# A change to a kernel

A Trainium2 kernel in Tile. Each change is traced through the code before it is run; then its result is given, and at the end why.

## The inputs

From the reference program:

~~~python
D_MODEL = 1024
BATCH = 1
SEQ = 256
DEPTH = 2
MEM_LEN = 256
EPS = 1e-6
D_FF = 2816
CONV_WIDTH = 3
CONV_CH = D_MODEL // 2
SWA_HEADS = 8
SWA_KV_HEADS = 2
SWA_HEAD_DIM = 64
WINDOW = 128
MOBA_HEADS = 8
MOBA_KV_HEADS = 4
MOBA_HEAD_DIM = D_MODEL // MOBA_HEADS
MOBA_BLOCK = 256
MOBA_TOPK = 3
MOBA_Q_CHUNK = 16
REL_BUCKETS = 32
REL_MAX_DIST = 128
REL_HEADS = SWA_HEADS
XA_HEADS = 4
XA_HEAD_DIM = 128
XA_W = XA_HEADS * XA_HEAD_DIM
N_EVEN = (DEPTH + 1) // 2
N_ODD = DEPTH // 2
SWA_Q_W = SWA_HEADS * SWA_HEAD_DIM
SWA_KV_W = SWA_KV_HEADS * SWA_HEAD_DIM
EVEN_IN = 3 * CONV_CH + SWA_Q_W + 2 * SWA_KV_W
EVEN_MIX = CONV_CH + SWA_Q_W
MOBA_Q_W = MOBA_HEADS * MOBA_HEAD_DIM
MOBA_KV_W = MOBA_KV_HEADS * MOBA_HEAD_DIM
ODD_IN = MOBA_Q_W + 2 * MOBA_KV_W
kernel_name = 'hybrid_shortconv_swa_moba_macaron'
_drawn_inputs = setup_inputs
def setup_inputs(seed: int = 0) -> dict:
    key = jax.random.key(seed)
    ks = jax.random.split(key, 32)
    f32 = jnp.float32
    def w(k, shape, fan_in):
        return jax.random.normal(k, shape, f32) * fan_in ** -0.5
    def gain(k, shape):
        return 1.0 + 0.02 * jax.random.normal(k, shape, f32)
    return {
        'x': jax.random.normal(ks[0], (BATCH, SEQ, D_MODEL), f32),
        'mem': jax.random.normal(ks[1], (BATCH, MEM_LEN, D_MODEL), f32),
        'ffn1_norm': gain(ks[2], (DEPTH, D_MODEL)),
        'ffn1_w_gate': w(ks[3], (DEPTH, D_MODEL, D_FF), D_MODEL),
        'ffn1_w_up': w(ks[4], (DEPTH, D_MODEL, D_FF), D_MODEL),
        'ffn1_w_down': w(ks[5], (DEPTH, D_FF, D_MODEL), D_FF),
        'mix_norm': gain(ks[6], (DEPTH, D_MODEL)),
        'ev_w_in': w(ks[7], (N_EVEN, D_MODEL, EVEN_IN), D_MODEL),
        'ev_conv_w': w(ks[8], (N_EVEN, CONV_WIDTH, CONV_CH), CONV_WIDTH),
        'ev_sinks': 0.5 * jax.random.normal(ks[9], (N_EVEN, SWA_HEADS), f32),
        'ev_w_out': w(ks[10], (N_EVEN, EVEN_MIX, D_MODEL), EVEN_MIX),
        'od_w_in': w(ks[11], (N_ODD, D_MODEL, ODD_IN), D_MODEL),
        'od_w_out': w(ks[12], (N_ODD, MOBA_Q_W, D_MODEL), MOBA_Q_W),
        'rel_bias': 0.2 * jax.random.normal(ks[13], (REL_BUCKETS, REL_HEADS), f32),
        'xa_norm': gain(ks[14], (DEPTH, D_MODEL)),
        'xa_w_q': w(ks[15], (DEPTH, D_MODEL, XA_W), D_MODEL),
        'xa_w_kv': w(ks[16], (DEPTH, D_MODEL, 2 * XA_W), D_MODEL),
        'xa_w_o': w(ks[17], (DEPTH, XA_W, D_MODEL), XA_W),
        'mem_norm': gain(ks[18], (D_MODEL,)),
        'ffn2_norm': gain(ks[19], (DEPTH, D_MODEL)),
        'ffn2_w_gate': w(ks[20], (DEPTH, D_MODEL, D_FF), D_MODEL),
        'ffn2_w_up': w(ks[21], (DEPTH, D_MODEL, D_FF), D_MODEL),
        'ffn2_w_down': w(ks[22], (DEPTH, D_FF, D_MODEL), D_FF),
        'final_norm': gain(ks[23], (D_MODEL,)),
    }
def setup_inputs(seed=0):
    import zlib
    import numpy as np
    out = dict(_drawn_inputs(seed))
    spreads = {}
    factors = {'ffn1_norm': 4.157,
     'ev_sinks': 5.402,
     'xa_norm': 8.0,
     'mem_norm': 8.0,
     'ffn2_norm': 6.158,
     'final_norm': 2.901}
    for name, (base, spread) in spreads.items():
        noise = np.random.default_rng([zlib.crc32(name.encode()), seed]).standard_normal(out[name].shape)
        drawn = base * np.exp(spread * noise) if base else spread * noise
        out[name] = __import__('jax').numpy.asarray(drawn.astype(out[name].dtype))
    for name, factor in factors.items():
        out[name] = (out[name] * factor).astype(out[name].dtype)
    return out
~~~

## The kernel

This version passes the check below.

~~~python
import heapq
import math
from collections import deque
from contextlib import ExitStack
from itertools import chain
import numpy as np
import concourse.bacc as bacc
import concourse.bass as bass
import concourse.tile as tile
from concourse import mybir
from concourse.bass_utils import run_bass_kernel_spmd
from concourse.masks import make_identity
F32 = mybir.dt.float32
F32R = mybir.dt.float32r
AF = mybir.ActivationFunctionType
ALU = mybir.AluOpType
AX = mybir.AxisListType
PSUM = bass.MemoryType.PSUM
DRAM = bass.MemoryType.DRAM
P = 128
D = 1024
KT = D // P
S = 256
FF = 2816
FT = FF // P
DEPTH = 2
EPS = 1e-6
NEG = -1e30
BUCKETS = 32
MAX_DIST = 128
WINDOW = 128
BLK = 8
CHUNK = 16
NTILES = 4 * (2 * KT * FT + FT * KT) + KT * 18 + KT * KT + KT * 16 + KT * KT + 2 * (KT * 12 + 4 * KT)
NORMS = ["ffn1_norm", "mix_norm", "xa_norm", "ffn2_norm"]
VCOL = {(n, l): (i * DEPTH + l) * KT for i, n in enumerate(NORMS) for l in range(DEPTH)}
VCOL["mem_norm"] = len(NORMS) * DEPTH * KT
VCOL["conv"] = VCOL["mem_norm"] + KT
NVEC = VCOL["conv"] + 3 * 4
class Stream:
    AHEAD_BLOCKS = 4
    AHEAD_CHUNKS = 3
    BUFS = 5
    def __init__(self, nc, pool, src):
        self.nc, self.pool, self.src = nc, pool, src
        self.order = []
        self.raw, self.split = {}, {}
        self.n_loaded = self.n_split = 0
        self.due = deque()
        self.n_due = 0
    def load(self, cuts=(0, CHUNK)):
        c = self.n_loaded
        t = self.raw[c] = self.pool.tile([P, CHUNK * P], F32, name="raw", bufs=4)
        self.n_loaded += 1
        for i, j in zip(cuts, cuts[1:]):
            self.nc.sync.dma_start(t[:, i * P:j * P], self.src[c][:, i * P:j * P])
            yield
    def _load_to(self, n):
        while self.n_loaded < min(n, NTILES // CHUNK):
            for _ in self.load():
                pass
    def _due_to(self, n):
        while self.n_due < min(n, NTILES // BLK):
            self.due.append(self.n_due)
            self.n_due += 1
    def fill(self, cuts=(0, BLK)):
        if not self.due:
            return
        b = self.due.popleft()
        c, o = divmod(b * BLK, CHUNK)
        self._load_to(c + 1)
        raw = self.raw[c][:, o * P:(o + BLK) * P]
        hi = self.pool.tile([P, BLK * P], F32R, name="whi", bufs=self.BUFS)
        lo = self.pool.tile([P, BLK * P], F32R, name="wlo", bufs=self.BUFS)
        for i, j in zip(cuts, cuts[1:]):
            at = slice(i * P, j * P)
            self.nc.scalar.activation(hi[:, at], raw[:, at], AF.Copy)
            self.nc.vector.tensor_tensor(lo[:, at], raw[:, at], hi[:, at].bitcast(F32), op=ALU.subtract)
        self.split[b] = (hi, lo)
        self.split.pop(b - self.BUFS, None)
        self.n_split = b + 1
    def flush(self):
        while self.due:
            self.fill()
    def take(self, name, layer, row, col, n=1):
        i = len(self.order)
        for k in range(n):
            self.order.append((name, layer, row, col + k * P))
        b, o = divmod(i, BLK)
        assert o + n <= BLK
        self._load_to(b * BLK // CHUNK + 1 + self.AHEAD_CHUNKS)
        self._due_to(b + 1 + self.AHEAD_BLOCKS)
        while self.n_split <= b:
            self.fill()
        hi, lo = self.split[b]
        return hi[:, o * P:(o + n) * P], lo[:, o * P:(o + n) * P]
class Order:
    def __init__(self):
        self.t = 0.0
        self.tasks = []
        self.n = 0
    def after(self, delay, fn, cost):
        heapq.heappush(self.tasks, (self.t + delay, self.n, fn, cost))
        self.n += 1
    def run(self, fillers):
        fillers = deque(fillers)
        while self.tasks or fillers:
            if self.tasks and self.tasks[0][0] <= self.t:
                self._task()
                continue
            ready = fillers[0][0]() if fillers else math.inf
            if ready <= self.t or (fillers and not self.tasks):
                _, fn, cost = fillers.popleft()
                self.t = max(self.t, ready if ready < math.inf else self.t)
                self.t += cost
                fn()
            elif self.tasks and self.tasks[0][0] <= ready:
                self.t = self.tasks[0][0]
                self._task()
            else:
                self.t = ready
    def _task(self):
        _, _, fn, cost = heapq.heappop(self.tasks)
        self.t += cost
        fn()
def always():
    return 0.0
def build(nc, tc, ctx, a):
    consts = ctx.enter_context(tc.tile_pool(name="consts", bufs=1))
    wpool = ctx.enter_context(tc.tile_pool(name="wpool", bufs=1))
    act = ctx.enter_context(tc.tile_pool(name="act", bufs=1))
    psum = ctx.enter_context(tc.tile_pool(name="psum", bufs=1, space=PSUM))
    dram = ctx.enter_context(tc.tile_pool(name="dram", bufs=1, space=DRAM))
    def acc_tile():
        return psum.tile([P, 512], F32, name="acc", bufs=4)
    def sc_tile():
        return psum.tile([P, 512], F32, name="sc", bufs=2)
    def tr_tile():
        return psum.tile([P, 512], F32, name="tr", bufs=2)
    def w1():
        return act.tile([P, S], F32, name="w1", bufs=8)
    def w2():
        return act.tile([P, 512], F32, name="w2", bufs=6)
    x = consts.tile([P, KT, S], F32, name="x")
    vecs = consts.tile([P, NVEC], F32, name="vecs")
    ws = Stream(nc, wpool, a["w"])
    nc.sync.dma_start(vecs, a["vecs"])
    pieces = chain(ws.load((0, 6, CHUNK)), ws.load((0, 8, CHUNK)))
    for k, n in ((0, 1), (1, 2), (3, 2), (5, 3)):
        nc.sync.dma_start(x[:, k:k + n], a["xT"][:, k:k + n])
        next(pieces)
    ws._load_to(ws.AHEAD_CHUNKS)
    ident = consts.tile([P, P], F32, name="ident")
    make_identity(nc, ident)
    ones = consts.tile([P, 1], F32, name="ones")
    nc.gpsimd.memset(ones, 1.0)
    mhalf = consts.tile([P, 2], F32, name="mhalf")
    nc.gpsimd.memset(mhalf, -0.5)
    pe = Order()
    def col(key, k):
        c = VCOL[key] + k
        return vecs[:, c:c + 1]
    class Normed:
        pass
    def new_normed(key, name, n_bufs, keep=False):
        n = Normed()
        n.key = key
        n.x = [None] * KT
        n.name, n.n_bufs = name, n_bufs
        n.acc = None
        n.ready = False
        n.waiting = []
        n.keep = keep
        return n
    def normed_tile(n, k, src):
        g = col(n.key, k)
        n.x[k] = x2 = act.tile([P, 2 * S], F32R, name=n.name, bufs=n.n_bufs)
        nc.scalar.activation(x2[:, :S], src, AF.Copy, scale=g)
        nc.vector.scalar_tensor_tensor(x2[:, S:], src, g, x2[:, :S].bitcast(F32), op0=ALU.mult, op1=ALU.subtract)
        if not n.ready:
            squares(n, k, src)
    def squares(n, k, src):
        if k == 0:
            n.acc = act.tile([P, S], F32, name="sqacc", bufs=2)
            nc.gpsimd.tensor_tensor(n.acc, src, src, op=ALU.mult)
            return
        sq = act.tile([P, S], F32, name="sq", bufs=2)
        if k < KT - 1:
            nc.gpsimd.tensor_tensor(sq, src, src, op=ALU.mult)
            nc.gpsimd.tensor_tensor(n.acc, n.acc, sq, op=ALU.add)
        else:
            nc.scalar.activation(sq, src, AF.Square)
            nc.vector.tensor_tensor(n.acc, n.acc, sq, op=ALU.add)
    def norm_scale(n, delay=2300):
        def sums():
            pt = tr_tile()
            for t in range(2):
                nc.tensor.matmul(pt[:, t:t + 1], n.acc[:, t * P:(t + 1) * P], ones, start=True, stop=True)
            ms = act.tile([P, 2], F32, name="ms", bufs=2)
            nc.vector.tensor_scalar(ms, pt[:, :2], 1.0 / D, EPS, op0=ALU.mult, op1=ALU.add)
            n.rcol = act.tile([P, 2], F32, name="rcolm" if n.keep else "rcol", bufs=1 if n.keep else 2)
            nc.gpsimd.tensor_tensor(n.rcol, ms, mhalf, op=ALU.pow)
            pe.after(1700, spread, 120)
        def spread():
            pt = tr_tile()
            for t in range(2):
                nc.tensor.transpose(pt[:, t * P:(t + 1) * P], n.rcol[:, t:t + 1].to_broadcast([P, P]), ident)
            n.rbc = act.tile([P, S], F32, name="rbcm" if n.keep else "rbc", bufs=1 if n.keep else 2)
            nc.scalar.activation(n.rbc, pt[:, :S], AF.Copy)
            n.ready = True
            for fn in n.waiting:
                fn()
            n.waiting = []
        pe.after(delay, sums, 250)
    def when_scaled(n, fn):
        if n.ready:
            fn()
        else:
            n.waiting.append(fn)
    def mm(ps, w, x2, start, stop):
        nc.tensor.matmul(ps, w[0], x2, start=start, stop=False)
        nc.tensor.matmul(ps[:, :S], w[1], x2[:, :S], start=False, stop=stop)
    def mm_narrow(ps, w, x2, start, stop):
        nc.tensor.matmul(ps[:, :S], w[0], x2[:, :S], start=start, stop=False)
        nc.tensor.matmul(ps[:, :S], w[0], x2[:, S:], start=False, stop=False)
        nc.tensor.matmul(ps[:, :S], w[1], x2[:, :S], start=False, stop=stop)
    def join(out, ps):
        nc.scalar.activation(out, ps[:, S:], AF.Copy)
        nc.vector.tensor_tensor(out, ps[:, :S], out, op=ALU.add)
        return out
    def group(name, layer, c, n, evac, n_k=KT):
        def go():
            ps = acc_tile()
            for k in range(n_k):
                mm_narrow(ps, ws.take(name, layer, k * P, c), n.x[k], k == 0, k == n_k - 1)
            when_scaled(n, lambda: evac(ps[:, :S]))
        return always, go, n_k * 327
    def group_tok(name, layer, c, n, evac):
        def go():
            ps = [acc_tile() for _ in range(2)]
            for k in range(KT):
                wh, wl = ws.take(name, layer, k * P, c, 4)
                for t in range(2):
                    xh, xl = (n.x[k][:, h * S + t * P:h * S + (t + 1) * P] for h in range(2))
                    nc.tensor.matmul(ps[t], xh, wh, start=k == 0, stop=False)
                    nc.tensor.matmul(ps[t], xh, wl, start=False, stop=False)
                    nc.tensor.matmul(ps[t], xl, wh, start=False, stop=k == KT - 1)
            when_scaled(n, lambda: evac(ps))
        return always, go, KT * 1300
    def add_to_x(j, part, nxt):
        nc.vector.tensor_tensor(x[:, j], part, x[:, j], op=ALU.add)
        normed_tile(nxt, j, x[:, j])
    def split_tile(src):
        x2 = act.tile([P, 2 * S], F32R, name="h", bufs=FT)
        nc.scalar.activation(x2[:, :S], src, AF.Copy)
        nc.vector.tensor_tensor(x2[:, S:], src, x2[:, :S].bitcast(F32), op=ALU.subtract)
        return x2
    def to_tokens(out):
        def go():
            for u in range(2):
                for c in range(2):
                    pt = tr_tile()
                    for k in range(4):
                        nc.tensor.transpose(pt[:, k * P:(k + 1) * P], x[:, 4 * c + k, u * P:(u + 1) * P], ident)
                    nc.scalar.activation(out[:, u, c * 512:(c + 1) * 512], pt, AF.Copy)
        return go
    def ffn(which, layer, n, nxt, first=False, last=False):
        h = [None] * FT
        cur = {}
        def gates():
            for f in range(3):
                cur[f] = acc_tile()
            for k in range(KT):
                for f in range(3):
                    w = ws.take(f"{which}_w_gate", layer, k * P, f * P)
                    mm(cur[f], w, n.x[k], k == 0, k == KT - 1)
            for f in range(3):
                cur[f] = join(w1(), cur[f])
        def gate_up(f, part):
            def go():
                ps = acc_tile()
                w = f"{which}_w_{'up' if part else 'gate'}"
                for k in range(KT):
                    mm(ps, ws.take(w, layer, k * P, f * P), n.x[k], k == 0, k == KT - 1)
                t = join(w1(), ps)
                if part == 0:
                    cur[f] = t
                else:
                    when_scaled(n, lambda: evac(f, cur[f], t))
            return always, go, KT * 327
        def evac(f, g, u):
            nc.vector.tensor_tensor(g, g, n.rbc, op=ALU.mult)
            nc.scalar.activation(g, g, AF.Silu)
            ws.fill()
            nc.vector.tensor_tensor(u, g, u, op=ALU.mult)
            ws.fill()
            h[f] = split_tile(u)
            ws.flush()
        def down(j):
            def go():
                ps = acc_tile()
                for k in range(FT):
                    mm(ps, ws.take(f"{which}_w_down", layer, k * P, j * P), h[k], k == 0, k == FT - 1)
                t = join(w1(), ps)
                nc.vector.scalar_tensor_tensor(t, t, 0.5, n.rbc, op0=ALU.mult, op1=ALU.mult)
                add_to_x(j, t, nxt)
                ws.flush()
            return always, go, FT * 327
        def down_tok():
            ss = act.tile([P, 2, 2], F32, name="ss", bufs=1)
            late = 2 * (ws.BUFS - 1)
            half_r = act.tile([P, 2], F32, name="half_r", bufs=1)
            pe.after(30000, lambda: nc.vector.tensor_scalar(half_r, n.rcol, 0.5, None, op0=ALU.mult), 0)
            pss = {}
            def half(c, t, fs):
                def go():
                    if c not in pss:
                        pss[c] = [acc_tile() if c == 0 else sc_tile() for _ in range(2)]
                    for f in fs:
                        if (f, c) not in got:
                            got[f, c] = ws.take(f"{which}_w_down", layer, f * P, c * 512, 4)
                        wh, wl = got[f, c]
                        for u in t:
                            ps = pss[c][u]
                            hh, hl = (h[f][:, m * S + u * P:m * S + (u + 1) * P] for m in range(2))
                            nc.tensor.matmul(ps, hh, wh, start=f == 0, stop=False)
                            nc.tensor.matmul(ps, hh, wl, start=False, stop=False)
                            nc.tensor.matmul(ps, hl, wh, start=False, stop=f == FT - 1)
                    if fs[-1] == FT - 1:
                        for u in t:
                            evac_tok(c, u, pss[c][u])
                return always, go, len(fs) * len(t) * 654
            got = {}
            def evac_tok(c, u, ps):
                y = xtok[:, u, c * 512:(c + 1) * 512]
                nc.vector.scalar_tensor_tensor(y, ps, half_r[:, u:u + 1], y, op0=ALU.mult, op1=ALU.add)
                nc.scalar.activation(w2(), y, AF.Square, accum_out=ss[:, u, c:c + 1])
                if c == 0:
                    nc.gpsimd.tensor_tensor(y, y, gfin[:, :512], op=ALU.mult)
                    return
                ms = act.tile([P, 1], F32, name="ms", bufs=2)
                nc.vector.tensor_tensor(ms, ss[:, u, 0:1], ss[:, u, 1:2], op=ALU.add)
                nc.vector.tensor_scalar(ms, ms, 1.0 / D, EPS, op0=ALU.mult, op1=ALU.add)
                r = act.tile([P, 1], F32, name="rcol", bufs=2)
                nc.gpsimd.tensor_tensor(r, ms, mhalf[:, 0:1], op=ALU.pow)
                nc.scalar.activation(xtok[:, u, :512], xtok[:, u, :512], AF.Copy, scale=r)
                nc.scalar.dma_start(a["out"][u * P:(u + 1) * P, :512], xtok[:, u, :512])
                nc.vector.scalar_tensor_tensor(y, y, r, gfin[:, 512:], op0=ALU.mult, op1=ALU.mult)
                nc.sync.dma_start(a["out"][u * P:(u + 1) * P, 512:], y)
            both = (0, 1)
            return [half(0, both, range(i, i + 2)) for i in range(0, FT, 2)] \
                + [half(1, both, range(FT - late)), half(1, (0,), range(FT - late, FT)), half(1, (1,), range(FT - late, FT))]
        norm_scale(n)
        ups = [gate_up(f, part) for f in range(FT) for part in range(2)]
        if first:
            ups[:6] = [(always, gates, 3 * KT * 327)] + ups[1:6:2]
        if last:
            xtok = act.tile([P, 2, D], F32, name="bias", bufs=1)
            gfin = act.tile([P, D], F32, name="kT", bufs=2)
            src = a["final_norm"]
            nc.sync.dma_start(gfin, bass.AP(tensor=src.tensor, offset=src.offset, ap=[[0, P], [1, D]]))
            pe.after(20000, to_tokens(xtok), 2000)
        pe.run(ups + (down_tok() if last else [down(j) for j in range(KT)]))
    def softmax(ps, spans, bias, sink):
        pr = w2()
        m = act.tile([P, 2], F32, name="m", bufs=4)
        neg = act.tile([P, 2], F32, name="neg", bufs=4)
        den = act.tile([P, 2], F32, name="den", bufs=4)
        inv = act.tile([P, 2], F32, name="inv", bufs=4)
        if bias is None:
            nc.vector.tensor_reduce(neg, ps.rearrange("p (t k) -> p t k", t=2), axis=AX.X, op=ALU.max, negate=True)
            src = ps
        else:
            for t, (a0, a1) in enumerate(spans):
                nc.vector.tensor_tensor_reduce(pr[:, a0:a1], ps[:, a0:a1], bias[:, a0:a1], 1.0,
                                               NEG if sink is None else sink, ALU.add, ALU.max, m[:, t:t + 1])
            nc.vector.tensor_scalar(neg, m, -1.0, None, op0=ALU.mult)
            src = pr
        for t, (a0, a1) in enumerate(spans):
            nc.scalar.activation(pr[:, a0:a1], src[:, a0:a1], AF.Exp, bias=neg[:, t:t + 1], accum_out=den[:, t:t + 1])
        if sink is not None:
            es = act.tile([P, 2], F32, name="es", bufs=4)
            nc.scalar.activation(es, neg, AF.Exp, bias=sink)
            ws.fill()
            nc.vector.tensor_tensor(den, den, es, op=ALU.add)
        else:
            ws.fill()
        nc.vector.reciprocal(inv, den)
        for t, (a0, a1) in enumerate(spans):
            nc.vector.tensor_scalar(pr[:, a0:a1], pr[:, a0:a1], inv[:, t:t + 1], None, op0=ALU.mult)
        return pr
    CAUSAL = ((0, P), (P, 3 * P))
    FULL = ((0, S), (S, 2 * S))
    def scores(q, k, causal):
        ps = sc_tile()
        if causal:
            nc.tensor.matmul(ps[:, :P], q[:, :P], k[:, :P], start=True, stop=True)
            nc.tensor.matmul(ps[:, P:3 * P], q[:, P:], k, start=True, stop=True)
        else:
            for t in range(2):
                nc.tensor.matmul(ps[:, t * S:(t + 1) * S], q[:, t * P:(t + 1) * P], k, start=True, stop=True)
        return ps
    def turn(pr, causal):
        pt = tr_tile()
        blocks = ((0, 0), (1, 1), (2, 2)) if causal else ((0, 0), (1, 2), (2, 1), (3, 3))
        for to, at in blocks:
            nc.tensor.transpose(pt[:, to * P:(to + 1) * P], pr[:, at * P:(at + 1) * P], ident)
        n = len(blocks) * P
        out = w2()
        nc.scalar.activation(out[:, :n], pt[:, :n], AF.Copy)
        return out
    def weigh(out, v, pT, causal):
        nc.tensor.matmul(out, v(0), pT[:, :S], start=True, stop=False)
        if causal:
            nc.tensor.matmul(out[:, P:], v(1), pT[:, S:3 * P], start=False, stop=True)
        else:
            nc.tensor.matmul(out, v(1), pT[:, S:], start=False, stop=True)
    def attend(heads, done, causal):
        n = len(heads)
        state = {}
        def go_scores():
            pss = [scores(q, k, causal) for q, k, *_ in heads]
            state["p"] = [softmax(ps if not causal else ps[:, :3 * P], CAUSAL if causal else FULL, b, s)
                          for ps, (_, _, _, b, s, _) in zip(pss, heads)]
            pe.after(2600 + 1500 * n, go_turn, 250 * n)
        def go_turn():
            state["pT"] = [turn(p, causal) for p in state["p"]]
            pe.after(700 + 300 * n, go_weigh, 700 * n)
        def go_weigh():
            out = sc_tile()[:, :S]
            for pT, (_, _, v, _, _, (r0, r1)) in zip(state["pT"], heads):
                weigh(out[r0:r1], v, pT, causal)
            done(split_tile(out))
            ws.flush()
        pe.after(900, go_scores, 660 * n if causal else 900 * n)
    def out_proj(name, layer, o, nxt, early):
        n_k = len(o)
        fillers = []
        for js in (range(0, 3), range(3, 6), range(6, 8)):
            ps = {}
            cut = early if js[0] == 0 else n_k
            for part in (range(0, cut), range(cut, n_k)):
                if not part:
                    continue
                for j in js:
                    def ready(part=part):
                        got = [o[k] for k in part]
                        return math.inf if any(g is None for g in got) else max(g[1] for g in got)
                    def go(j=j, part=part, ps=ps):
                        if part[0] == 0:
                            ps[j] = acc_tile()
                        for k in part:
                            mm_narrow(ps[j], ws.take(name, layer, k * P, j * P), o[k][0], k == 0, k == n_k - 1)
                        if part[-1] == n_k - 1:
                            add_to_x(j, ps[j][:, :S], nxt)
                            ws.flush()
                    fillers.append((ready, go, len(part) * 327))
        return fillers
    dists = [dram.tile([8, P, 384], F32, name=f"dists{i}") for i in range(2)]
    def make_bias():
        tab = consts.tile([BUCKETS + 1, 8], F32, name="tab")
        nc.sync.dma_start(tab[:BUCKETS], a["rel_bias"])
        nc.gpsimd.memset(tab[BUCKETS:BUCKETS + 1], NEG)
        sinks = consts.tile([P, 8], F32, name="sinks")
        nc.sync.dma_start(sinks, bass.AP(tensor=a["ev_sinks"].tensor, offset=a["ev_sinks"].offset, ap=[[0, P], [1, 8]]))
        oh = wpool.tile([BUCKETS + 1, 768], F32, name="raw", bufs=4)
        nc.sync.dma_start(oh, a["onehot"])
        by = act.tile([8, 768], F32, name="kT", bufs=2)
        for h in range(2):
            pt = tr_tile()
            nc.tensor.matmul(pt[:8, :384], tab, oh[:, h * 384:(h + 1) * 384], start=True, stop=True)
            nc.vector.tensor_copy(by[:, h * 384:(h + 1) * 384], pt[:8, :384])
        for i, d in enumerate(dists):
            nc.sync.dma_start(d, by[:, None, i * 384:(i + 1) * 384].to_broadcast([8, P, 384]))
        return sinks
    def load_bias(which):
        t = act.tile([P, 8, 384], F32, name="bias", bufs=1)
        d = dists[which]
        for to, at, n in ((0, 255, P), (P, 127, S)):
            nc.sync.dma_start(t[:, :, to:to + n],
                              bass.AP(tensor=d.tensor, offset=d.offset + at, ap=[[383, P], [P * 384, 8], [1, n]]))
        return t
    def k_groups(name, layer, c, n, kT, n_heads):
        def evac(h):
            return lambda t: nc.vector.tensor_tensor(kT[:, h], t, n.rbc, op=ALU.mult)
        return [group(name, layer, c + h * P, n, evac(h)) for h in range(n_heads)]
    def v_group(name, layer, c, n, v):
        def evac(pss):
            for t, ps in enumerate(pss):
                nc.scalar.activation(v[:, t], ps, AF.Copy, scale=n.rcol[:, t:t + 1])
        return [group_tok(name, layer, c, n, evac)]
    def kv_tiles():
        return (act.tile([P, 4, S], F32, name="kT", bufs=2), act.tile([P, 2, 512], F32, name="v", bufs=2))
    def collector(o, i):
        def done(t):
            o[i] = (t, pe.t + 900)
        return done
    def even_mixer(n, nxt, bias, sinks, extra):
        kT = act.tile([P, S], F32, name="kev", bufs=1)
        v = act.tile([P, 2, P], F32, name="vev", bufs=1)
        o = [None] * 8
        def evac_k(t):
            nc.vector.tensor_tensor(kT, t, n.rbc, op=ALU.mult)
        def evac_v(t):
            vT = w1()
            nc.vector.tensor_tensor(vT, t, n.rbc, op=ALU.mult)
            def go():
                pt = tr_tile()
                for i in range(2):
                    nc.tensor.transpose(pt[:, i * P:(i + 1) * P], vT[:, i * P:(i + 1) * P], ident)
                nc.scalar.activation(v.rearrange("p t d -> p (t d)"), pt[:, :S], AF.Copy)
            pe.after(800, go, 150)
        def evac_q(i):
            def fn(t):
                q = act.tile([P, S], F32, name="q", bufs=3)
                nc.vector.scalar_tensor_tensor(q, t, 64 ** -0.5, n.rbc, op0=ALU.mult, op1=ALU.mult)
                heads = []
                for s in range(2):
                    r = (64 * s, 64 * s + 64)
                    h = i + 4 * s
                    heads.append((q[r[0]:r[1]], kT[r[0]:r[1]], lambda t, r=r: v[:, t, r[0]:r[1]], bias[:, h],
                                  sinks[:, h:h + 1], r))
                attend(heads, collector(o, 4 + i), True)
            return fn
        conv = {}
        def evac_c(c):
            def fn(t):
                conv[c] = act.tile([P, S], F32, name="cg", bufs=2)
                nc.vector.tensor_tensor(conv[c], t, n.rbc, op=ALU.mult)
            return fn
        def evac_u(c):
            def fn(t):
                u = w1()
                nc.vector.tensor_tensor(u, t, n.rbc, op=ALU.mult)
                cv = act.tile([P, S + 2], F32, name="cv", bufs=2)
                nc.gpsimd.memset(cv[:, :2], 0.0)
                nc.gpsimd.tensor_tensor(cv[:, 2:], u, conv[c], op=ALU.mult)
                conv[c] = cv
            return fn
        def evac_b(c):
            def fn(t):
                cv = conv[c]
                taps = [col("conv", j * 4 + c) for j in range(3)]
                b = w1()
                nc.vector.tensor_tensor(b, t, n.rbc, op=ALU.mult)
                y = w1()
                nc.vector.tensor_scalar(y, cv[:, :S], taps[0], None, op0=ALU.mult)
                nc.vector.scalar_tensor_tensor(y, cv[:, 1:S + 1], taps[1], y, op0=ALU.mult, op1=ALU.add)
                nc.vector.scalar_tensor_tensor(y, cv[:, 2:S + 2], taps[2], y, op0=ALU.mult, op1=ALU.add)
                nc.vector.tensor_tensor(y, y, b, op=ALU.mult)
                collector(o, c)(split_tile(y))
                ws.flush()
            return fn
        W = "ev_w_in"
        f = [group(W, 0, 2048, n, evac_k), group(W, 0, 2176, n, evac_v)]
        f += [group(W, 0, 1536 + i * P, n, evac_q(i)) for i in range(4)]
        for c in range(4):
            f += [group(W, 0, 512 + c * P, n, evac_c(c)), group(W, 0, 1024 + c * P, n, evac_u(c)),
                  group(W, 0, c * P, n, evac_b(c))]
        norm_scale(n)
        pe.run(f + extra + out_proj("ev_w_out", 0, o, nxt, 8))
    def odd_mixer(n, nxt, bias, extra):
        kT, v = kv_tiles()
        o = [None] * 8
        def evac_q(h):
            def fn(t):
                q = act.tile([P, S], F32, name="q", bufs=3)
                nc.vector.scalar_tensor_tensor(q, t, 128 ** -0.5, n.rbc, op0=ALU.mult, op1=ALU.mult)
                c = h // 2
                attend([(q, kT[:, c], lambda t: v[:, t, c * P:(c + 1) * P], bias[:, h], None, (0, P))],
                       collector(o, h), True)
            return fn
        W = "od_w_in"
        f = k_groups(W, 0, 1024, n, kT, 4) + v_group(W, 0, 1536, n, v)
        f += [group(W, 0, h * P, n, evac_q(h)) for h in range(8)]
        norm_scale(n)
        pe.run(f + extra + out_proj("od_w_out", 0, o, nxt, 5))
    def memory(layer, n, nxt, kT, v, extra):
        o = [None] * 4
        def evac_q(h):
            def fn(t):
                q = act.tile([P, S], F32, name="q", bufs=3)
                nc.vector.scalar_tensor_tensor(q, t, 128 ** -0.5, n.rbc, op0=ALU.mult, op1=ALU.mult)
                attend([(q, kT[:, h], lambda t: v[:, t, h * P:(h + 1) * P], None, None, (0, P))],
                       collector(o, h), False)
            return fn
        norm_scale(n)
        pe.run([group("xa_w_q", layer, h * P, n, evac_q(h)) for h in range(4)] + extra
               + out_proj("xa_w_o", layer, o, nxt, 2))
    xn = lambda key: new_normed(key, "x", KT)
    n = xn(("ffn1_norm", 0))
    ws._due_to(ws.AHEAD_BLOCKS)
    for k in range(KT):
        normed_tile(n, k, x[:, k])
        if k % 2 == 0:
            ws.fill(((0, 3, 6, BLK), (0, 4, BLK), (0, BLK), (0, BLK))[k // 2])
    nxt = xn(("mix_norm", 0))
    early = {}
    def biases():
        early["sinks"] = make_bias()
        early["bias"] = load_bias(0)
    mn = new_normed("mem_norm", "h", FT, keep=True)
    def load_mem():
        mem = wpool.tile([P, KT, S], F32, name="raw", bufs=4)
        nc.sync.dma_start(mem, a["memT"])
        return mem
    def mem_scale():
        mem = load_mem()
        for k in range(KT):
            squares(mn, k, mem[:, k])
        norm_scale(mn, 30000)
    pe.after(30000, biases, 0)
    pe.after(60000, mem_scale, 0)
    ffn("ffn1", 0, n, nxt, first=True)
    bias, sinks = early["bias"], early["sinks"]
    kv = {}
    def mem_keys(layer):
        kv[layer] = kv_tiles()
        pe.after(9000, lambda: [normed_tile(mn, k, m[:, k]) for m in [load_mem()] for k in range(KT)], 0)
        return k_groups("xa_w_kv", layer, 0, mn, kv[layer][0], 4)
    def mem_values(layer):
        return v_group("xa_w_kv", layer, 512, mn, kv[layer][1])
    n, nxt = nxt, xn(("xa_norm", 0))
    even_mixer(n, nxt, bias, sinks, mem_keys(0))
    bias = load_bias(1)
    n, nxt = nxt, xn(("ffn2_norm", 0))
    memory(0, n, nxt, *kv[0], mem_values(0))
    n, nxt = nxt, xn(("ffn1_norm", 1))
    ffn("ffn2", 0, n, nxt)
    n, nxt = nxt, xn(("mix_norm", 1))
    ffn("ffn1", 1, n, nxt)
    n, nxt = nxt, xn(("xa_norm", 1))
    odd_mixer(n, nxt, bias, mem_keys(1))
    n, nxt = nxt, xn(("ffn2_norm", 1))
    memory(1, n, nxt, *kv[1], mem_values(1))
    ffn("ffn2", 1, nxt, None, last=True)
    assert len(ws.order) == NTILES, (len(ws.order), NTILES)
    return ws.order
def onehot():
    dist = 255 - np.arange(384)
    n = np.maximum(dist, 0)
    exact = BUCKETS // 2
    nf = np.maximum(n, 1).astype(np.float32)
    large = exact + (np.log(nf / np.float32(exact)) / np.float32(math.log(MAX_DIST / exact))
                     * np.float32(BUCKETS - exact)).astype(np.int32)
    bucket = np.where(n < exact, n, np.minimum(large, BUCKETS - 1))
    rows = np.zeros((BUCKETS + 1, 2, 384), np.float32)
    for w, ok in enumerate(((dist >= 0) & (dist < WINDOW), dist >= 0)):
        row = np.where(ok, bucket, BUCKETS)
        rows[row, w, np.arange(384)] = 1.0
    return rows.reshape(BUCKETS + 1, 768)
def tokens_last(m):
    return np.ascontiguousarray(m.reshape(S, KT, P).transpose(2, 1, 0))
def kernel(**inputs):
    inp = {k: np.asarray(v) for k, v in inputs.items()}
    nc = bacc.Bacc("TRN2", target_bir_lowering=False, num_devices=1)
    shapes = {"w": (NTILES // CHUNK, P, CHUNK * P), "xT": (P, KT, S), "memT": (P, KT, S), "vecs": (P, NVEC), "final_norm": (1, D),
              "rel_bias": (BUCKETS, 8), "ev_sinks": (1, 8), "onehot": (BUCKETS + 1, 768)}
    a = {k: nc.dram_tensor(f"in_{k}", s, F32, kind="ExternalInput").ap() for k, s in shapes.items()}
    a["out"] = nc.dram_tensor("out", (S, D), F32, kind="ExternalOutput").ap()
    with tile.TileContext(nc, schedule_with_timeline_sim=True) as tc, ExitStack() as ctx:
        order = build(nc, tc, ctx, a)
    heads = np.concatenate([np.r_[i * 64:i * 64 + 64, (i + 4) * 64:(i + 4) * 64 + 64] for i in range(4)])
    cols = np.r_[0:1536, 1536 + heads, 2048:2304]
    rows = np.r_[0:512, 512 + heads]
    w = {k: inp[k] for k in inp if "_w_" in k}
    w["ev_w_in"] = inp["ev_w_in"][:, :, cols]
    w["ev_w_out"] = inp["ev_w_out"][:, rows]
    stream = np.empty((NTILES // CHUNK, P, CHUNK, P), inp["x"].dtype)
    for i, (name, layer, r, c) in enumerate(order):
        stream[i // CHUNK, :, i % CHUNK] = w[name][layer, r:r + P, c:c + P]
    vecs = [inp[n][l].reshape(KT, P) for n in NORMS for l in range(DEPTH)]
    vecs += [inp["mem_norm"].reshape(KT, P)]
    vecs += [inp["ev_conv_w"][0].reshape(12, P)]
    arrays = {
        "w": stream.reshape(shapes["w"]),
        "xT": tokens_last(inp["x"][0]),
        "memT": tokens_last(inp["mem"][0]),
        "vecs": np.ascontiguousarray(np.concatenate(vecs).T),
        "final_norm": inp["final_norm"].reshape(1, D),
        "rel_bias": np.ascontiguousarray(inp["rel_bias"]),
        "ev_sinks": np.ascontiguousarray(inp["ev_sinks"]),
        "onehot": onehot(),
    }
    r = run_bass_kernel_spmd(nc, [{f"in_{k}": v for k, v in arrays.items()}], core_ids=[0])
    return r.results[0]["out"].reshape(1, S, D)
~~~

## The check

Each version is built for the chip and then run in the instruction-level simulator with its race detector on. The run must end, and the outputs must be finite and agree with the reference within bounds. A version can fail by a data race, a semaphore race, a deadlock, NaN or inf, wrong values, a read of memory that it has not written, or a refusal by the build. The simulator fills memory that was never written with NaN and refuses most reads of bytes that still belong to an earlier tile. Tile gives a tile its slot at its first write; tiles of one tag take their slots in the order in which the code first writes them, while other ready work may be reordered; a deadlock over slots is found when the kernel is built.

## Change 1, to the kernel above

~~~diff
--- before.py
+++ after.py
@@ -48,6 +48,7 @@
         self.n_loaded = self.n_split = 0
         self.due = deque()
         self.n_due = 0
+        self.fine = False
     def load(self, cuts=(0, CHUNK)):
         c = self.n_loaded
         t = self.raw[c] = self.pool.tile([P, CHUNK * P], F32, name="raw", bufs=4)
@@ -63,9 +64,10 @@
         while self.n_due < min(n, NTILES // BLK):
             self.due.append(self.n_due)
             self.n_due += 1
-    def fill(self, cuts=(0, BLK)):
+    def fill(self, cuts=None):
         if not self.due:
             return
+        cuts = cuts or ((0, BLK // 2, BLK) if self.fine else (0, BLK))
         b = self.due.popleft()
         c, o = divmod(b * BLK, CHUNK)
         self._load_to(c + 1)
@@ -208,6 +210,7 @@
             n.rbc = act.tile([P, S], F32, name="rbcm" if n.keep else "rbc", bufs=1 if n.keep else 2)
             nc.scalar.activation(n.rbc, pt[:, :S], AF.Copy)
             n.ready = True
+            ws.fine = False
             for fn in n.waiting:
                 fn()
             n.waiting = []
@@ -228,13 +231,19 @@
         nc.scalar.activation(out, ps[:, S:], AF.Copy)
         nc.vector.tensor_tensor(out, ps[:, :S], out, op=ALU.add)
         return out
-    def group(name, layer, c, n, evac, n_k=KT):
-        def go():
-            ps = acc_tile()
-            for k in range(n_k):
-                mm_narrow(ps, ws.take(name, layer, k * P, c), n.x[k], k == 0, k == n_k - 1)
-            when_scaled(n, lambda: evac(ps[:, :S]))
-        return always, go, n_k * 327
+    def group(name, layer, c, n, evac):
+        cell = []
+        def part(ks):
+            def go():
+                if ks[0] == 0:
+                    cell.append(acc_tile())
+                ps = cell[0]
+                for k in ks:
+                    mm_narrow(ps, ws.take(name, layer, k * P, c), n.x[k], k == 0, k == KT - 1)
+                if ks[-1] == KT - 1:
+                    when_scaled(n, lambda: evac(ps[:, :S]))
+            return always, go, len(ks) * 327
+        return [part(range(4)), part(range(4, 8))]
     def group_tok(name, layer, c, n, evac):
         def go():
             ps = [acc_tile() for _ in range(2)]
@@ -269,25 +278,26 @@
         cur = {}
         def gates():
             for f in range(3):
-                cur[f] = acc_tile()
+                cur[f, 0] = acc_tile()
             for k in range(KT):
                 for f in range(3):
                     w = ws.take(f"{which}_w_gate", layer, k * P, f * P)
-                    mm(cur[f], w, n.x[k], k == 0, k == KT - 1)
+                    mm(cur[f, 0], w, n.x[k], k == 0, k == KT - 1)
             for f in range(3):
-                cur[f] = join(w1(), cur[f])
-        def gate_up(f, part):
+                cur[f, 0] = join(w1(), cur[f, 0])
+        def gate_up(f, part, ks):
             def go():
-                ps = acc_tile()
+                if ks[0] == 0:
+                    cur[f, part] = acc_tile()
+                ps = cur[f, part]
                 w = f"{which}_w_{'up' if part else 'gate'}"
-                for k in range(KT):
+                for k in ks:
                     mm(ps, ws.take(w, layer, k * P, f * P), n.x[k], k == 0, k == KT - 1)
-                t = join(w1(), ps)
-                if part == 0:
-                    cur[f] = t
-                else:
-                    when_scaled(n, lambda: evac(f, cur[f], t))
-            return always, go, KT * 327
+                if ks[-1] == KT - 1:
+                    cur[f, part] = join(w1(), ps)
+                    if part == 1:
+                        when_scaled(n, lambda: evac(f, cur[f, 0], cur[f, 1]))
+            return always, go, len(ks) * 327
         def evac(f, g, u):
             nc.vector.tensor_tensor(g, g, n.rbc, op=ALU.mult)
             nc.scalar.activation(g, g, AF.Silu)
@@ -299,10 +309,13 @@
         def down(j):
             def go():
                 ps = acc_tile()
+                ws.fine = j == KT - 1
                 for k in range(FT):
-                    mm(ps, ws.take(f"{which}_w_down", layer, k * P, j * P), h[k], k == 0, k == FT - 1)
-                t = join(w1(), ps)
-                nc.vector.scalar_tensor_tensor(t, t, 0.5, n.rbc, op0=ALU.mult, op1=ALU.mult)
+                    w = ws.take(f"{which}_w_down", layer, k * P, j * P)
+                    (mm_narrow if ws.fine else mm)(ps, w, h[k], k == 0, k == FT - 1)
+                t = w1()
+                nc.vector.scalar_tensor_tensor(t, ps[:, :S] if ws.fine else join(t, ps), 0.5, n.rbc,
+                                               op0=ALU.mult, op1=ALU.mult)
                 add_to_x(j, t, nxt)
                 ws.flush()
             return always, go, FT * 327
@@ -351,9 +364,10 @@
             return [half(0, both, range(i, i + 2)) for i in range(0, FT, 2)] \
                 + [half(1, both, range(FT - late)), half(1, (0,), range(FT - late, FT)), half(1, (1,), range(FT - late, FT))]
         norm_scale(n)
-        ups = [gate_up(f, part) for f in range(FT) for part in range(2)]
-        if first:
-            ups[:6] = [(always, gates, 3 * KT * 327)] + ups[1:6:2]
+        halves = (range(4), range(4, KT))
+        ups = [(always, gates, 3 * KT * 327)] if first else []
+        ups += [gate_up(f, part, ks) for f in range(FT) for part in range(2) for ks in halves
+                if not (first and part == 0 and f < 3)]
         if last:
             xtok = act.tile([P, 2, D], F32, name="bias", bufs=1)
             gfin = act.tile([P, D], F32, name="kT", bufs=2)
@@ -483,7 +497,7 @@
     def k_groups(name, layer, c, n, kT, n_heads):
         def evac(h):
             return lambda t: nc.vector.tensor_tensor(kT[:, h], t, n.rbc, op=ALU.mult)
-        return [group(name, layer, c + h * P, n, evac(h)) for h in range(n_heads)]
+        return [f for h in range(n_heads) for f in group(name, layer, c + h * P, n, evac(h))]
     def v_group(name, layer, c, n, v):
         def evac(pss):
             for t, ps in enumerate(pss):
@@ -552,11 +566,12 @@
                 ws.flush()
             return fn
         W = "ev_w_in"
-        f = [group(W, 0, 2048, n, evac_k), group(W, 0, 2176, n, evac_v)]
-        f += [group(W, 0, 1536 + i * P, n, evac_q(i)) for i in range(4)]
+        f = group(W, 0, 2048, n, evac_k) + group(W, 0, 2176, n, evac_v)
+        for i in range(4):
+            f += group(W, 0, 1536 + i * P, n, evac_q(i))
         for c in range(4):
-            f += [group(W, 0, 512 + c * P, n, evac_c(c)), group(W, 0, 1024 + c * P, n, evac_u(c)),
-                  group(W, 0, c * P, n, evac_b(c))]
+            f += group(W, 0, 512 + c * P, n, evac_c(c)) + group(W, 0, 1024 + c * P, n, evac_u(c))
+            f += group(W, 0, c * P, n, evac_b(c))
         norm_scale(n)
         pe.run(f + extra + out_proj("ev_w_out", 0, o, nxt, 8))
     def odd_mixer(n, nxt, bias, extra):
@@ -572,7 +587,8 @@
             return fn
         W = "od_w_in"
         f = k_groups(W, 0, 1024, n, kT, 4) + v_group(W, 0, 1536, n, v)
-        f += [group(W, 0, h * P, n, evac_q(h)) for h in range(8)]
+        for h in range(8):
+            f += group(W, 0, h * P, n, evac_q(h))
         norm_scale(n)
         pe.run(f + extra + out_proj("od_w_out", 0, o, nxt, 5))
     def memory(layer, n, nxt, kT, v, extra):
@@ -585,7 +601,7 @@
                        collector(o, h), False)
             return fn
         norm_scale(n)
-        pe.run([group("xa_w_q", layer, h * P, n, evac_q(h)) for h in range(4)] + extra
+        pe.run([f for h in range(4) for f in group("xa_w_q", layer, h * P, n, evac_q(h))] + extra
                + out_proj("xa_w_o", layer, o, nxt, 2))
     xn = lambda key: new_normed(key, "x", KT)
     n = xn(("ffn1_norm", 0))
~~~

### Trace

1. Hunks in order.
- `Stream.__init__`: new flag `self.fine = False`.
- `fill`: default cuts become (0, 4, 8) when `fine`; touches `whi`, `wlo` (5 bufs each) and `raw`.
- `spread`: clears `ws.fine`.
- `group`: two fillers, k 0..3 and 4..7, sharing one `acc` tile through `cell`.
- `gates`, `gate_up`: `cur` keyed by (f, part); the same split; `join` into `w1` after the second half.
- `down`: j = 7 uses `mm_narrow` and reads `ps[:, :S]` directly.
- `ups`: list rebuilt.
- `k_groups`, `even_mixer`, `odd_mixer`, `memory`: flatten the pairs.
No pool size changes. Tile writes all semaphores. PSUM stays 4 `acc` + 2 `sc` + 2 `tr` = 8 banks.

2. Weight order. `ups` for `first` is `gates`, up0, up1, up2, gate3, up3, and so on, as before. Each half takes 4 tiles in k order. No timed task calls `ws.take`. The count stays `NTILES`, and 4-wide takes start at the same offsets, so `assert o + n <= BLK` holds. The host packs `stream` from `order`.

3. `fill` cuts. With `fine`, `at` is 0:512 and then 512:1024 floats. Both `hi` and `lo` are covered whole. The explicit cuts at the start are non-empty tuples, so `cuts or` keeps them.

4. Earlier fills against `whi` slots. Can a fill between two halves take a slot whose readers are issued later? `n_due` grows only in `take`, to b + 5 for the block b just taken. A fill therefore makes at most block b + 4, which reuses the slot of b − 1, and all of b − 1's matmuls are already issued. Block b stays in `self.split` until b + 5 is filled. The second half finds `self.split[b]` present. In `down_tok`, `got` holds 8 takes = 4 blocks, unchanged.

5. `down`, j = 7. Does `ws.fine` flip inside the k loop? It is set before the loop, and only `take` and `fill` run inside it; `spread` runs as a task of `pe`, between fillers. `mm_narrow` writes `ps[:, :S]` with `start=True` on k = 0 and accumulates 66 matmuls in all. The Trainium skill, PSUM — Partial Sum Buffer, states that the first flag clears the written-bits of the bank and that later matmuls add where bits are set. Columns 256..511 are never read. `scalar_tensor_tensor(t, ps[:, :S], 0.5, n.rbc)` runs on VectorE with one PSUM tensor input, which that page allows; it warns only against two. For j = 0..6, `join(t, ps)` writes `t` first. The flag stays true until the next `spread`, where it affects only cuts.

6. Open accumulation across tasks. Between halves, tasks use `sc_tile()` and `tr_tile()`, which are other banks; two live tiles do not share a bank. No task calls `acc_tile()`. No foreign `start=True` reaches the open bank.

7. Late binding. `lambda: evac(f, cur[f, 0], cur[f, 1])` is queued after both joins, and neither key is rewritten afterwards. It receives the `w1` tiles. In `group`, `ps` is local to the second `go`.

8. Slot pressure in an FFN: `w1` has 8 bufs, held until `n.ready`. Halves cost 1308. `sums` is due at 2300.
- Not `first`: halves end at 1308 and 2616; `sums` ends at 2866, so `spread` is due at 4566. The up0 halves end at 4174 and 5482, and `spread` runs at 5482. Two `w1` tiles are held.
- `first`: `gates` ends at 7848, `sums` at 8098, `spread` is due at 9798. Up0 ends at 10714. Four `w1` tiles are held, and three plus one `acc` tiles were freed by `join`.
Both fit with room.

9. Slot pressure in mixers: `acc` has 4 bufs. By the same clock, `spread` runs at 5482 after two groups, so two banks wait. In `memory`, `evac_q(0)` and `evac_q(1)` both fire then, with 3 `q` bufs.

10. Reads of `kT` and `v`. In `even_mixer`, `evac_k` and `evac_v` run at 5602. The `v` transpose is due at 6402 and now runs at 6910, between halves of q0; the first `go_weigh` is much later. In `odd_mixer`, the k and v groups precede all q groups. `xa_w_kv` groups use `mn.x`, made at +9000 in the mixer run; `extra` comes after at least 12 groups (31392). `mn.ready` was set in `ffn1`, whose run ends only when all tasks are drained.

11. The tight case is `v` in `memory`. `mem_values` is the filler after q3, and `go_weigh` of head 0 reads `v`. The clock runs from 0.
- 5602: `evac_q` for heads 0 and 1; scores are due at 6502.
- q2 first half ends at 6910. Scores0 ends at 7810, turn0 due 11910. Scores1 ends at 8710, turn1 due 12810.
- q2 second half ends at 10018; scores2 is due at 10918.
- q3 first half ends at 11326. Scores2 ends at 12226, turn2 due 16326.
- Turn0 ends at 12476, so weigh0 is due at 13476.
- Turn1 is not yet due (12810 > 12476). The q3 second half ends at 13784; scores3 is due at 14684.

12. At t = 13784 the heap holds turn1 (12810), weigh0 (13476), scores3 (14684) and turn2 (16326). `run` tests `self.tasks[0][0] <= self.t` before any filler. Turn1 runs and ends at 14034. Weigh0 is due, 13476 ≤ 14034, so it runs next. The `group_tok` filler that writes `v[:, t]` has not been traced yet. `weigh` issues `nc.tensor.matmul(out, v(0), ...)` on `v[:, 0, 0:128]`.

13. The same clock on the passing code.
- q0 ends at 2616, `sums` at 2866, q1 at 5482, `spread` at 5602, q2 at 8218.
- Scores0 ends at 9118 (turn0 due 13218), scores1 at 10018 (turn1 due 14118). Scores2, due 9118, ends at 10918.
- q3 ends at 13534. Turn0 ends at 13784, weigh0 is due at 14784.
- At 13784 the earliest task is 14118, so the v filler runs and `evac` writes `v` at once.
The old order put the write first by a margin of 334. The split removes that order.

14. Who writes `kv[0][1]` earlier? `kv_tiles()` in `mem_keys(0)` creates it; `k_groups` writes only `kT`. The sole writer is `activation(v[:, t], ps, AF.Copy, ...)` in `v_group`. The read by head 0 therefore comes first in program order. Tile then records no dependency on a write, and the later write is ordered after the read. The same happens in layer 1.

15. Weighing. Steps 2 to 10 close. Steps 11 to 14 give a fault fixed at trace time, on every schedule: head 0 of the layer 0 cross-attention reads `v` before any write. In layer 0 it is the first tile of tag `v`, so the bytes were never written. How the builder treats a read of a tile that has no slot yet is not in the printed lines; a refusal at build is possible, as is NaN reported downstream. The forecast is a read of unwritten memory.

Verdict before the run: it reads memory that it has not written, or goes out of bounds (chance of passing: 4 in 100).

### Result

The version read memory that it had not written, or went out of bounds.

~~~text
RuntimeError: Attempt to read data for sbuf tensor v_2046 (id: 314) accessed memory that's uninitialized
~~~

## Trying a fix

Steps 11 to 14 found it: `v_2046` (id: 314) is likely the `v` tile that head 0's `weigh` reads too early. The repair must put the `mem_values` filler before every `go_weigh`; moving it ahead of q3 in `memory` serves both layers and keeps the halves.

~~~diff
--- before.py
+++ after.py
@@ -602,6 +602,6 @@
             return fn
         norm_scale(n)
-        pe.run([f for h in range(4) for f in group("xa_w_q", layer, h * P, n, evac_q(h))] + extra
-               + out_proj("xa_w_o", layer, o, nxt, 2))
+        qs = [f for h in range(4) for f in group("xa_w_q", layer, h * P, n, evac_q(h))]
+        pe.run(qs[:6] + extra + qs[6:] + out_proj("xa_w_o", layer, o, nxt, 2))
     xn = lambda key: new_normed(key, "x", KT)
     n = xn(("ffn1_norm", 0))
~~~

At 10018 the second half of q2 ends and the earliest task is due at 10918, so the value filler runs next and writes `v`; the first turn, due at 11910, and every weigh follow. The weight order moves by whole blocks and `order` repacks it. Two `acc` tiles are taken with no other open, and `w2` and `q` slots are released by issued readers. The remaining risk is a second fault hidden after this read. Chance of passing: 90 in 100.

The patched version passed the check.

The run confirms that `v` is now written before the first read in both layers; it does not show how far the order could drift, and the patched version was not run on a chip. The patch cures the fault and keeps the halves. It gives up the value group as filler after q3, and the order still rests on the clock. By the code, placing `extra` ahead of all of `qs` would write `v` first whatever the clock, since only a q group queues a `go_weigh` (not run).

## Why change 1 failed

The deciding rule is in the code: `Order.run` takes every due task before the next filler. Before the change only the clock protected these lines: at 13784 the earliest task was due at 14118, so the filler ran first. A chip would be harmed too: the code gives that matmul no value projection to read, so head 0 would be weighted from stale SBUF bytes (not run).

The trace in hindsight. The forecast before the run was right, by the right cause. Step 12 decided it, and the clocks of steps 11 and 13 recount as written.

Step 13 is wrong about its "margin of 334": that is the wait until `go_turn` of head 1, which does not read `v`. The reader, `go_weigh` of head 0, was due at 14784, which is 1000 after the clock of 13784. That 1000 is not the margin either, because tasks that fall due in between also advance the clock.

Step 4 says that `n_due` grows only in `take`. It leaves out the call `ws._due_to(ws.AHEAD_BLOCKS)` before the first FFN, which queues blocks 0 to 3 for five slots and does no harm.

The result settles the doubt of step 15: the build accepted the early read, and the simulator refused it before any NaN was reported. Step 14's "no dependency on a write" rested on builder lines that are not printed. The patched version passed, so the check found no second fault behind this read.

To carry over. When a change alters the size, cost or order of fillers, or the cost or delay of timed tasks, in a trace-time scheduler such as `Order`, rerun its clock for every timed task that reads a tile written by a later filler, and check that the write is still traced first or that a readiness test guards the read.
